# A change to a kernel

A Trainium2 kernel in Tile. Each change is traced through the code before it is run; then its result is given, and at the end why.

## The inputs

From the reference program:

~~~python
D_MODEL = 1024
BATCH = 1
SEQ = 1024
DEPTH = 1
DEC_BATCH = 8
DEC_SEQ = 4
PAST_LEN = 4096
PAGE_SIZE = 128
ATTN_WIDTH = D_MODEL // 2
HEAD_DIM = 64
N_HEADS = ATTN_WIDTH // HEAD_DIM
N_KV_HEADS = 2
GROUP = N_HEADS // N_KV_HEADS
KV_WIDTH = N_KV_HEADS * HEAD_DIM
WINDOW = 128
POOL_WIDTH = D_MODEL - ATTN_WIDTH
POOL_WINDOWS = (2, 4, 8, 16)
N_POOL_GROUPS = len(POOL_WINDOWS)
POOL_GROUP_WIDTH = POOL_WIDTH // N_POOL_GROUPS
POOL_STATE = max(POOL_WINDOWS) - 1
IN_WIDTH = ATTN_WIDTH + 2 * KV_WIDTH + POOL_WIDTH
MIX_WIDTH = ATTN_WIDTH + POOL_WIDTH
D_FF = ((8 * D_MODEL + 3 * 256 - 1) // (3 * 256)) * 256
PLE_DIM = 256
EPS = 1e-6
kernel_name = "hymba_pool_swa_sink_decoder_step"
_drawn_inputs = setup_inputs
def setup_inputs(seed: int = 0) -> dict:
    key = jax.random.key(seed)
    ks = jax.random.split(key, 24)
    f32 = jnp.float32
    def nrm(k, shape, scale):
        return jax.random.normal(k, shape, f32) * scale
    def gain(k, shape):
        return 1.0 + 0.1 * jax.random.normal(k, shape, f32)
    return {
        "x_prompt": nrm(ks[0], (BATCH, SEQ, D_MODEL), 1.0),
        "x_sample": nrm(ks[1], (DEC_BATCH, DEC_SEQ, D_MODEL), 1.0),
        "p_prompt": nrm(ks[2], (DEPTH, BATCH, SEQ, PLE_DIM), 1.0),
        "p_sample": nrm(ks[3], (DEPTH, DEC_BATCH, DEC_SEQ, PLE_DIM), 1.0),
        "cache_k": nrm(ks[4], (DEPTH, DEC_BATCH, WINDOW, N_KV_HEADS, HEAD_DIM), 1.0),
        "cache_v": nrm(ks[5], (DEPTH, DEC_BATCH, WINDOW, N_KV_HEADS, HEAD_DIM), 1.0),
        "state_pool": nrm(ks[6], (DEPTH, DEC_BATCH, POOL_STATE, POOL_WIDTH), 1.0),
        "norm_mix_pre": gain(ks[7], (DEPTH, D_MODEL)),
        "norm_mix_post": gain(ks[8], (DEPTH, D_MODEL)),
        "norm_ffn_pre": gain(ks[9], (DEPTH, D_MODEL)),
        "norm_ffn_post": gain(ks[10], (DEPTH, D_MODEL)),
        "w_in": nrm(ks[11], (DEPTH, D_MODEL, IN_WIDTH), D_MODEL ** -0.5),
        "w_out": nrm(ks[12], (DEPTH, MIX_WIDTH, D_MODEL), MIX_WIDTH ** -0.5),
        "attn_sinks": nrm(ks[13], (DEPTH, N_HEADS), 0.5),
        "w_pool": nrm(ks[14], (DEPTH, N_POOL_GROUPS, POOL_GROUP_WIDTH, POOL_GROUP_WIDTH), POOL_GROUP_WIDTH ** -0.5),
        "pool_scale": gain(ks[15], (DEPTH, POOL_WIDTH)),
        "w_gate": nrm(ks[16], (DEPTH, D_MODEL, D_FF), D_MODEL ** -0.5),
        "w_up": nrm(ks[17], (DEPTH, D_MODEL, D_FF), D_MODEL ** -0.5),
        "w_down": nrm(ks[18], (DEPTH, D_FF, D_MODEL), D_FF ** -0.5),
        "w_ple": nrm(ks[19], (DEPTH, PLE_DIM, D_MODEL), PLE_DIM ** -0.5),
        "w_ple_gate": nrm(ks[20], (DEPTH, D_MODEL, D_MODEL), D_MODEL ** -0.5),
    }
def setup_inputs(seed=0):
    import zlib
    import numpy as np
    out = dict(_drawn_inputs(seed))
    spreads = {}
    factors = {'attn_sinks': 8.0}
    for name, (base, spread) in spreads.items():
        noise = np.random.default_rng([zlib.crc32(name.encode()), seed]).standard_normal(out[name].shape)
        drawn = base * np.exp(spread * noise) if base else spread * noise
        out[name] = __import__('jax').numpy.asarray(drawn.astype(out[name].dtype))
    for name, factor in factors.items():
        out[name] = (out[name] * factor).astype(out[name].dtype)
    return out
~~~

## The kernel

This version passes the check below. Parts that the changes do not touch are left out, as marked.

~~~python
from contextlib import ExitStack
import numpy as np
import concourse.bass as bass
import concourse.tile as tile
from concourse import mybir
from concourse._compat import with_exitstack
from concourse.masks import make_identity
F32 = mybir.dt.float32
F32R = mybir.dt.float32r
AF = mybir.ActivationFunctionType
ALU = mybir.AluOpType
AX = mybir.AxisListType
NOSYNC = mybir.DependencyInfo(mybir.DependencyClass.NoSync, mybir.DependencyReason.DATA)
P = 128
D = 1024
KC = D // P
SEQ = 1024
NDEC, DSEQ = 8, 4
T = SEQ + NDEC * DSEQ
G = 3
N = T // G
NS = (N,) * G
OFF = tuple(N * g for g in range(G + 1))
NX = N
TB = 3
WIN = 128
NB = SEQ // WIN
PW = (2, 4, 8, 16)
PST = 15
FFC = 22
SLAB = 2
NSLAB = FFC // SLAB
QN = T // 4
HN = 2 * QN
PITCH = 320
PIECE = 160
PARTS = {0: ((1, 0, 0, 352),), 1: ((0, 352, 0, 176), (1, 352, 176, 176)), 2: ((0, 0, 0, 352),)}
FIRST = 14
LOOK = 4
PLE = 256
EPS = 1e-6
NEG = -1.0e30
UPRE = 16
UEXT = PST + DSEQ
ULEN = UPRE + SEQ + NDEC * UEXT
W_PAIRS = 4
W_RAW = 3
ROWS = 11
WARM = 9
A_SLOTS = 28
@with_exitstack
def trunk_kernel(
    ctx: ExitStack,
    tc: tile.TileContext,
    x,
    p,
    w_in,
    w_out_a,
    w_out_b,
    w_pool,
    w_gu,
    w_dn,
    w_pg,
    w_ple,
    gains,
    pscale,
    sink_p,
    sink_d,
    masks,
    dmask,
    pfix,
    ck,
    cv,
    st,
    y_o,
    kp_o,
    vp_o,
    pp_o,
    ks_o,
    vs_o,
    vn_o,
    ps_o,
):
    nc = tc.nc
    te, ve, se, ge = nc.tensor, nc.vector, nc.scalar, nc.gpsimd
    cpool = ctx.enter_context(tc.tile_pool(name="cpool", bufs=1))
    wpool = ctx.enter_context(tc.tile_pool(name="wpool", bufs=1))
    apool = ctx.enter_context(tc.tile_pool(name="apool", bufs=1))
    spool = ctx.enter_context(tc.tile_pool(name="spool", bufs=2))
    singles = ExitStack()
    psum = [singles.enter_context(tc.tile_pool(name="psum", bufs=8, space=bass.MemoryType.PSUM))]
    dpool = ctx.enter_context(tc.tile_pool(name="dpool", bufs=1, space=bass.MemoryType.DRAM))
    cnt = [0]
    def nm(s):
        cnt[0] += 1
        return f"{s}{cnt[0]}"
    def act_tile(shape, dt=F32, s="a"):
        return apool.tile(shape, dt, tag="a", bufs=A_SLOTS, name=nm(s))
    def half(g, dt=F32, s="h"):
        return act_tile([P, 4, NS[g]], dt, s)
    pinned = [False]
    def mt(out, src):
        ins = te.transpose(out, src, ident)
        if pinned[0]:
            tc.keep_in_program_order(ins)
    def mm(*args, **kw):
        ins = te.matmul(*args, **kw)
        if pinned[0]:
            tc.keep_in_program_order(ins)
    early = []
    def pair():
        if early:
            return early.pop(0)
        return psum[0].tile([P, 2, 512], F32, tag="p", name=nm("b"))
    def bank():
        return psum[0].tile([P, 512], F32, tag="b", name=nm("b"))
    def tmp(n, s="t", dt=F32):
        return spool.tile([P, n], dt, tag="row", bufs=ROWS, name=nm(s), padded_shape=[P, HN])
    def row(s="r"):
        return tmp(HN, s).rearrange("p (i n) -> p i n", n=QN)
    def runs(dt=F32, s="f"):
        return act_tile([P, 4, PITCH], dt, s)[:, :, :QN]
    def by_chunk(a):
        return a.rearrange("p (c i) n -> p c i n", i=2)
    def const(shape, src=None, s="c", dt=F32):
        t = cpool.tile(shape, dt, name=nm(s))
        if src is not None:
            nc.scalar.dma_start(t, src)
        return t
    gn = const([P, 4, KC])
    xr = {(0, 0): half(0, s="xr")}
    for dst, src in ((xr[0, 0][:, 0, :], x[:, 0, OFF[0] : OFF[1]]), (gn, gains)):
        tc.keep_in_program_order(nc.scalar.dma_start(dst, src))
    psc, skp, skd = const([P, 4]), const([P, 8]), const([P, 2])
    ident = const([P, P])
    make_identity(nc, ident)
    ones = const([P, P])
    ge.memset(ones, 1.0)
    mean_r = const([P, P], dt=F32R)
    ge.tensor_scalar(mean_r, ones, 1.0 / D, None, op0=ALU.mult)
    epst = const([P, 1])
    ge.memset(epst, EPS)
    plan = []
    fixed = [False]
    kept = [False]
    def keep(ins):
        if kept[0]:
            tc.keep_in_program_order(ins)
        return ins
    def fix(ins):
        if fixed[0]:
            tc.keep_in_program_order(ins)
    def split(hi, lo, src, alone=False):
        fix(ve.tensor_copy(hi, src) if alone else se.copy(hi, src))
        fix(ve.tensor_tensor(lo, src, hi.bitcast(F32), op=ALU.subtract))
    raws, pairs = {}, {}
    in_a = set()
    queued = []
    def queue(ins):
        if queued and queued[0] is not None:
            tc.add_manual_dep(ins.ins, queued[0], NOSYNC, reason="order of loads")
        if queued:
            queued[0] = ins.ins.name
    def w_load(j):
        if j >= len(plan) or j in raws:
            return
        src, shape = plan[j]
        t = act_tile(shape) if j in in_a else wpool.tile(shape, F32, tag="wr", bufs=W_RAW, name=nm("wr"))
        queue(keep(nc.sync.dma_start(t, src)))
        raws[j] = t
    def w_tile(shape, s):
        return wpool.tile(shape, F32R, tag="wp", bufs=2 * W_PAIRS, name=nm(s))
    def w_split(j, home=None):
        if j >= len(plan) or j in pairs:
            return
        w_load(j)
        shape = plan[j][1]
        hi, lo = (home(shape, F32R) if home else w_tile(shape, s) for s in ("wh", "wl"))
        split(hi, lo, raws[j])
        pairs[j] = (hi, lo)
    def weights(j, ahead=W_PAIRS - 1):
        for i in range(j, j + ahead + 1):
            w_split(i)
            w_load(i + 1)
        return pairs[j]
    def add_plan(src, shape):
        plan.append((src, shape))
        return len(plan) - 1
    U0 = [add_plan(w_in[6 + c], [P, KC, P]) for c in range(4)]
    WK = add_plan(w_in[0], [P, KC, P])
    WV = add_plan(w_in[1], [P, KC, P])
    WQ = [add_plan(w_in[2 + c], [P, KC, P]) for c in range(4)]
    WOP = [add_plan(w_out_a[1, j], [P, 4, 256]) for j in range(2)]
    WOA, WO = [], []
    for _ in range(2):
        WOA.append([add_plan(w_out_a[0, j], [P, 4, 256]) for j in range(2)])
        WO.append([None] * 4 + [add_plan(w_out_b[m], [P, KC, P]) for m in range(4)])
    ITEMS = []
    def item(kind, *js):
        ITEMS.append((kind, js))
        return len(ITEMS) - 1
    def direct_item(src, shape):
        return item("direct", add_plan(src, shape))
    def row_plan(c, i):
        return add_plan(w_gu[c, i], [P, KC, P])
    AHEAD = [(c, (0,)) for c in range(FIRST)]
    AHEAD += [(c, (1,)) for c in range(FIRST)]
    AHEAD += [(c, (0, 1)) for c in range(FIRST, FFC)]
    WA = [item("direct", row_plan(c, 0)) for c, _ in AHEAD]
    WG = []
    for c in range(FFC):
        jg, ju = row_plan(c, 0), row_plan(c, 1)
        in_a.add(ju)
        WG.append((jg, ju))
    SETS = [list(range(i, min(i + 2, NSLAB))) for i in range(0, NSLAB, 2)]
    DOWN = ("P1", "P2", "S2", "S3", "P4", "S1", "S4")
    PLAIN = {"P1": "11", "P2": "12", "P4": "22"}
    DFORM = ("S3", "S1", "S2", "S4")
    OPERAND = {"P1": "B11", "P2": "B21", "P4": "T4", "S2": "T2", "S3": "T3", "S1": "T1", "S4": "B22"}
    WDN = {}
    down_d = [dpool.tile([P, len(ps), 4, 512], F32, name=nm("dd")) for ps in SETS]
    def down_quarter(q, e):
        ps = SETS[e]
        r, c = int(q[1]) - 1, int(q[0]) - 1
        return w_dn[ps[0] : ps[0] + len(ps), c, :, r, :].rearrange("s p n -> p s n")
    for k in DOWN:
        for e, ps in enumerate(SETS):
            if k in PLAIN:
                src = down_quarter(PLAIN[k], e)
# ... lines 230 to 232 left out
    PAIRS = ((5, 4), (7, 6), (1, 0), (3, 2))
    FORMS = ("S2", "S4", "S3", "S1")
    LATE = ("S4", "S1", "S2", "S3", "P4")
    gate_d = [dpool.tile([P, 4, 2, 512], F32, name=nm("gd")) for _ in range(4)]
# ... lines 237 to 242 left out
    for k in LATE:
        for n, (a, b) in enumerate(PAIRS):
            if k == "P4":
                W2[k, a] = item("half", add_plan(w_pg[b][:, 4:8, :], [P, 4, P]), 0)
# ... lines 247 to 250 left out
    def plans(kind, js):
        return () if kind == "loaded" else js[:1] if kind == "half" else js
    def half_tile(j, k):
        t = w_tile([P, KC, P], "w2")
        hl = t[:, 0:4, :], t[:, 4:8, :]
        split(*hl, raws[j][:, k : k + 4, :])
        return hl
    def need(k, ahead=LOOK):
        for i in range(len(made), max(k + 1, min(k + ahead + 1, until[0]))):
            kind, js = ITEMS[i]
            if kind == "loaded":
                made[i] = w_tile([P, 2, 512], "wf")
                queue(nc.sync.dma_start(made[i].bitcast(F32), js[0]))
                continue
            for j in plans(kind, js):
                w_load(j)
            if kind == "direct":
                w_split(js[0], act_tile if i == WE[1] else None)
                made[i] = pairs[js[0]]
            else:
                made[i] = half_tile(*js)
            for kind, js in ITEMS[i + 1 : min(i + 3, until[0])]:
                for j in plans(kind, js):
                    w_load(j)
        return made[k]
    now, dve = [0.0], [0.0]
    chains = []
    share = [0.6]
    def step(ch):
        try:
            load, wait = next(ch[0])
        except StopIteration:
            chains.remove(ch)
            return
        dve[0] = max(dve[0], now[0]) + load / share[0]
        ch[1] = dve[0] + wait
    def turn(n):
        now[0] += n
        for ch in [ch for ch in chains if ch[2]] or list(chains):
            while ch in chains and ch[1] <= now[0]:
                step(ch)
    def chain(steps, wait=0, alone=False):
        chains.append([steps, now[0] + wait, alone])
    def finish(ch_list):
        for ch in ch_list:
            for _ in ch[0]:
                pass
            chains.remove(ch)
    divide = [0]
    def gemm(ps, ops, start=True, stop=True, onto=False):
        last = len(ops) - 1
        kw = dict(skip_group_check=True) if onto else {}
        start = start and not onto
        for i, (wh, wl, xh, xl) in enumerate(ops):
            divide[0] -= divide[0] > 1
            if divide[0] == 1 and not (start and i == 0):
                divide[0] = 0
                for cols in (slice(0, PIECE), slice(PIECE, ps.shape[-1])):
                    mm(ps[:, cols], wh, xh[:, cols], start=False, stop=False, **kw)
            else:
                mm(ps, wh, xh, start=start and i == 0, stop=False, **kw)
            mm(ps, wh, xl, start=False, stop=False, **kw)
            mm(ps, wl, xh, start=False, stop=stop and i == last, **kw)
            turn(3 * ps.shape[-1] / N)
    def ops8(w, xs):
        wh, wl = w
        return [
            (wh[:, k, :], wl[:, k, :], xs[k // 4][0][:, k % 4, :], xs[k // 4][1][:, k % 4, :])
            for k in range(KC)
        ]
    ordered = [True]
    def order(ins):
        if ordered[0]:
            tc.keep_in_program_order(ins)
    summed = []
    def rstd_steps(acc, wait=8, refine=10):
        n = acc.shape[1]
        hl = [tmp(n, "hl", F32R) for _ in range(2)]
        order(se.copy(hl[0], acc))
        order(ve.tensor_tensor(hl[1], acc, hl[0].bitcast(F32), op=ALU.subtract))
        summed.append(n)
        yield 4, wait
        if n == HN:
            ps = pair()[:, :, :QN]
            two = [ps[:, i, :] for i in range(2)]
        else:
            ps = bank()[:, :n]
            two = [ps]
        m = n // len(two)
        for i, v in enumerate(two):
            for h in range(2):
                mm(v, mean_r, hl[h][:, i * m : (i + 1) * m], start=h == 0, stop=h == 1)
        sq, low = tmp(n, "sq"), tmp(n, "lw")
        def like_ps(a):
            return a.rearrange("p (i n) -> p i n", n=m) if len(two) > 1 else a
        order(se.activation(like_ps(acc), ps, AF.Abs_reciprocal_sqrt, bias=epst))
        order(se.activation(sq, acc, AF.Square))
        order(se.activation(low, acc, AF.Identity, scale=-0.5))
        yield 0, refine
        order(ve.scalar_tensor_tensor(like_ps(sq), ps, epst, like_ps(sq), op0=ALU.add, op1=ALU.mult))
        order(ve.scalar_tensor_tensor(acc, sq, 3.0, low, op0=ALU.subtract, op1=ALU.mult))
        return acc
    def acc_tile(g):
        return tmp(NS[g], "acc")
    def sum_halves(sqs, g, pin=lambda ins: ins):
        a, b = sqs
        add = pin(ve.tensor_tensor(a, a, b, op=ALU.add))
        if g == 1:
            order(add)
        pin(ve.tensor_tensor(a[:, 0:2, :], a[:, 0:2, :], a[:, 2:4, :], op=ALU.add))
        acc = acc_tile(g)
        pin(ve.tensor_tensor(acc, a[:, 0, :], a[:, 1, :], op=ALU.add))
        return acc
    def bc4(r):
        return r.unsqueeze(1).to_broadcast([P, 4, r.shape[1]])
    def load(dst, src):
        tc.keep_in_program_order(nc.sync.dma_start(dst, src))
    tc.keep_in_program_order(se.activation(const([P, 1]), epst, AF.Abs_reciprocal_sqrt))
    warm = bank()
    for _ in range(WARM):
        te.matmul(warm[:, :P], ones, ones, start=True, stop=True)
    def x_load(g, h, cuts=(0, 4)):
        if (g, h) not in xr:
            xr[g, h] = half(g, s="xr")
        for a, b in zip(cuts, cuts[1:]):
            load(xr[g, h][:, a:b, :], x[:, 4 * h + a : 4 * h + b, OFF[g] : OFF[g + 1]])
    xs, acc1, r1 = [[None] * 2 for _ in range(G)], [None] * G, [None] * G
    def x_operand(g, h, behind=False):
        t = xr[g, h]
        hi, lo = half(g, F32R), half(g, F32R)
        for c in range(4):
            gc = gn[:, 0, 4 * h + c : 4 * h + c + 1]
            fix(se.activation(hi[:, c, :], t[:, c, :], AF.Identity, scale=gc))
            ins = ve.scalar_tensor_tensor(
                lo[:, c, :], t[:, c, :], gc, hi[:, c, :].bitcast(F32), op0=ALU.mult, op1=ALU.subtract
            )
            (order if behind else fix)(ins)
        xs[g][h] = hi, lo
    def x_square(g, h):
        t = xr[g, h]
        fix(se.activation(t, t, AF.Square))
        return t
    def fixing(ins):
        fix(ins)
        return ins
    def x_squares(g, done=()):
        sqs = [*done] + [x_square(g, h) for h in range(len(done), 2)]
        acc1[g] = sum_halves(sqs, g, fixing)
    def u_load(c, h):
        j = U0[c]
        if h == 0:
            shape = plan[j][1]
            raws[j] = act_tile(shape) if c == 3 else wpool.tile(shape, F32, tag="wr", bufs=W_RAW, name=nm("wr"))
        load(raws[j][:, 4 * h : 4 * h + 4, :], plan[j][0][:, 4 * h : 4 * h + 4, :])
    def u_split(c, h):
        j = U0[c]
        if h == 0:
            pairs[j] = w_tile(plan[j][1], "wh"), w_tile(plan[j][1], "wl")
        split(*(t[:, 4 * h : 4 * h + 4, :] for t in pairs[j]), raws[j][:, 4 * h : 4 * h + 4, :], (c, h) == (0, 0))
    u_load(0, 0)
    x_load(0, 0, (1, 2, 4))
# ... lines 412 to 434 left out
    wpl = wpool.tile([P, 4, P], F32, tag="wr", bufs=W_RAW, name="wpl")
    nc.sync.dma_start(wpl, w_pool)
    mixp, mixa = [None] * G, [None] * G
    def mix_tiles(g):
        return half(g, F32R, "mh"), half(g, F32R, "ml")
# ... lines 440 to 448 left out
    def toks(a, g):
        lo, hi = UPRE + OFF[g], UPRE + min(SEQ, OFF[g + 1])
        parts = [(a[:, lo:hi], slice(0, hi - lo))]
        if hi - lo < NS[g]:
            d = a[:, UPRE + SEQ : ULEN].rearrange("p (b t) -> p b t", t=UEXT)
            parts.append((d[:, :, PST:], slice(hi - lo, NS[g])))
        return parts
    def like(a, v):
        return a.rearrange("p (b t) -> p b t", t=DSEQ) if len(v.shape) == 3 else a
    us, ups = [], {}
    for c in range(4):
        ue = act_tile([P, ULEN])
        ge.memset(ue[:, 0:UPRE], 0.0)
        us.append(ue)
    def u_decode(c):
        return us[c][:, UPRE + SEQ : ULEN].rearrange("p (b t) -> p b t", t=UEXT)
    def u_prod(c, g, h):
        if h == 0:
            ups[c, g] = bank()
        ps = ups[c, g][:, : NS[g]]
        wh, wl = pairs[U0[c]]
        xh, xl = xs[g][h]
        for k in range(4):
            mm(ps, wh[:, 4 * h + k, :], xh[:, k, :], start=h == 0 and k == 0, stop=False)
            if g == h == 0:
                mm(ps, wl[:, 4 * h + k, :], xh[:, k, :], start=False, stop=False)
                mm(ps, wh[:, 4 * h + k, :], xl[:, k, :], start=False, stop=False)
            else:
                mm(ps, wh[:, 4 * h + k, :], xl[:, k, :], start=False, stop=False)
                mm(ps, wl[:, 4 * h + k, :], xh[:, k, :], start=False, stop=h == 1 and k == 3)
    def u_evict(c, g):
        for v, cols in toks(us[c], g):
            ve.tensor_tensor(v, like(ups[c, g][:, cols], v), like(r1[g][:, cols], v), op=ALU.mult)
    def u_norm(steps, g):
        try:
            next(steps)
        except StopIteration as e:
            r1[g] = e.value
# ... lines 487 to 529 left out
    def u_pool(c):
# ... lines 531 to 533 left out
        s = ue
        two = [act_tile([P, ULEN]) for _ in range(min(2, c + 1))]
        for sh in range(c + 1):
            k = 1 << sh
            s2 = two[sh % 2]
            lo = 2 * k - 1
            ge.tensor_tensor(s2[:, lo:ULEN], s[:, lo:ULEN], s[:, lo - k : ULEN - k], op=ALU.add)
# ... lines 541 to 549 left out
    def u_mix(c):
        for g in range(G):
            ps = bank()
            hi, lo = mixp[g][0][:, c, :], mixp[g][1][:, c, :]
            gemm(ps[:, : NS[g]], [(wplh[:, c, :], wpll[:, c, :], hi, lo)])
            gc = psc[:, c : c + 1]
            se.activation(hi, ps[:, : NS[g]], AF.Identity, scale=gc)
            ve.scalar_tensor_tensor(lo, ps[:, : NS[g]], gc, hi.bitcast(F32), op0=ALU.mult, op1=ALU.subtract)
    qm = act_tile([P, NDEC * P + 4 * NDEC * DSEQ], s="qm")
    ge.memset(qm, 0.0)
    qkv = [act_tile([P, T]) for i in range(2)]
    for i, j in enumerate([WK, WV, *WQ]):
        w = weights(j)
        if i < 4:
            qkv.append(act_tile([P, T]))
        dst = qkv[i]
        for g in range(G):
# ... lines 567 to 577 left out
    QS = P + DSEQ
# ... lines 579 to 591 left out
        ps = bank()
# ... lines 593 to 600 left out
    ps = bank()
# ... lines 602 to 605 left out
        at = lo_tok
# ... lines 607 to 617 left out
    def softmax(t, nh, scale, sk, nsk):
        mx = spool.tile([P, nh], F32, tag="mx", name=nm("mx"))
        ve.tensor_reduce(mx, t, axis=AX.X, op=ALU.max)
        nmx = spool.tile([P, nh], F32, tag="nmx", name=nm("nmx"))
        ve.scalar_tensor_tensor(nmx, mx, -scale, nsk, op0=ALU.mult, op1=ALU.min)
        es = spool.tile([P, nh], F32, tag="es", name=nm("es"))
        ve.tensor_tensor(es, sk, nmx, op=ALU.add)
        se.activation(es, es, AF.Exp)
        sm = spool.tile([P, nh], F32, tag="sm", name=nm("sm"))
# ... lines 627 to 634 left out
    def m4(i, n=4):
        return am[:, i, :].unsqueeze(1).to_broadcast([P, n, WIN])
    def v4(a):
        return a.rearrange("p (c k) -> p c k", k=WIN)
    def scores(b):
# ... lines 640 to 655 left out
        for kv in range(2):
            tk = t[:, 4 * kv : 4 * kv + 4, :]
            if b:
                for i in range(2):
                    two = both[kv][i].rearrange("p (c w k) -> p c w k", w=2, k=WIN)
                    th = tk[:, 2 * i : 2 * i + 2, :]
                    se.copy(th, two[:, :, 0, :])
                    ve.copy_predicated(th, m4(0, 2).bitcast(mybir.dt.int32), two[:, :, 1, :])
            else:
                ve.tensor_tensor(tk, v4(both[kv][0]), m4(1), op=ALU.add)
# ... lines 666 to 682 left out
    def values(b, parts):
        ptx, pty = parts
        heads = [(slice(64 * kv, 64 * kv + 64), slice(4 * kv, 4 * kv + 4)) for kv in range(2)]
        if not b:
            o = bank()
            for cols, hs in heads:
# ... lines 689 to 691 left out
        os2 = [bank() for _ in range(2)]
        halves = [slice(0, 64), slice(64, P)]
        for cols, hs in heads:
            for o, qs in zip(os2, halves):
                mm(o[cols, :256], vmix[:, b, cols], ptx[:, hs, qs], start=True, stop=False)
        for kv, (cols, hs) in enumerate(heads):
            for i in range(2):
                lo = (i + kv) % 2
                qs = halves[lo]
                mm(os2[lo][cols, :256], vtok[qs, b - 1 + lo, cols], pty[qs, hs, qs], start=False, stop=True)
        for o, qs in zip(os2, halves):
            put(o, b * WIN + qs.start, 64)
    ckt = act_tile([P, NDEC, WIN])
    cvt = act_tile([P, NDEC, P])
    NK = WIN + NDEC * DSEQ
# ... lines 707 to 710 left out
    def dscores():
        t = act_tile([P, 2, NK])
        kvs = [(kv, slice(64 * kv, 64 * kv + 64), bank()) for kv in range(2)]
        for b in range(NDEC):
            for _, rows, ps in kvs:
                mm(ps[:, :WIN], qm[rows, b * P : (b + 1) * P], ckt[rows, b, :], start=b == 0, stop=b == NDEC - 1)
        for _, rows, ps in kvs:
            mm(ps[:, WIN:NK], qd[rows], kT[rows, SEQ:], start=True, stop=True)
        for kv, _, ps in kvs:
            ve.tensor_tensor(t[:, kv, :], ps[:, :NK], dmt[:, kv, :], op=ALU.add)
        softmax(t, 2, 0.125, skd, nskd)
        return t
    def dturned(t):
        pt = act_tile([P, 4, P])
        ps = bank()
        for kv in range(2):
            mt(ps[:, kv * P : (kv + 1) * P], t[:, kv, :WIN])
            mt(ps[: NDEC * DSEQ, (2 + kv) * P : (3 + kv) * P], t[:, kv, WIN:])
        two = ps.rearrange("p (k r) -> p k r", r=P)
        ve.tensor_copy(pt[:, 0:2, :], two[:, 0:2, :])
        ve.tensor_copy(pt[: NDEC * DSEQ, 2:4, :], two[: NDEC * DSEQ, 2:4, :])
        return pt
    def dvalues(pt, o):
        heads = [slice(64 * kv, 64 * kv + 64) for kv in range(2)]
        for kv, cols in enumerate(heads):
            mm(o[cols, :P], vdec[:, cols], pt[: NDEC * DSEQ, 2 + kv, :], start=True, stop=False)
        by_b = lambda a: a.rearrange("p (c b j) -> p c b j", c=4, j=DSEQ)
        for b in range(NDEC):
            for kv, cols in enumerate(heads):
                mm(
                    by_b(o[cols, :P])[:, :, b, :],
# ... lines 742 to 746 left out
    def out_pool(m, g):
        wh, wl = weights(WOP[m // 2], 1)
        cols = slice((m % 2) * P, (m % 2 + 1) * P)
        ps = bank()
        hi, lo = mixp[g]
        gemm(ps[:, : NS[g]], [(wh[:, k, cols], wl[:, k, cols], hi[:, k, :], lo[:, k, :]) for k in range(4)])
        se.copy(ys[g][0][:, m, :], ps[:, : NS[g]])
    acc = [acc_tile(g) for g in range(G)]
    def squares_into(acc_g, src, first):
        if first:
            se.activation(acc_g, src, AF.Square)
        else:
            sq = tmp(src.shape[-1], "sq")
            se.activation(sq, src, AF.Square)
            ve.tensor_tensor(acc_g, acc_g, sq, op=ALU.add)
    def out_attn(m, g):
        wh, wl = weights(WOA[g != 2][m // 2], 1)
        cols = slice((m % 2) * P, (m % 2 + 1) * P)
        ps = bank()
        hi, lo = mixa[g]
        gemm(ps[:, : NS[g]], [(wh[:, k, cols], wl[:, k, cols], hi[:, k, :], lo[:, k, :]) for k in range(4)])
        yv = ys[g][0][:, m, :]
        ve.tensor_tensor(yv, yv, ps[:, : NS[g]], op=ALU.add)
        squares_into(acc[g], yv, m == 0)
        se.activation(yv, yv, AF.Identity, scale=gn[:, 1, m : m + 1])
    def out_proj(m, g):
        w = weights(WO[g != 2][m], 0)
        ps = bank()
        if ys[g][1] is None:
            ys[g][1] = half(g, s="y")
        gemm(ps[:, : NS[g]], ops8(w, [mixa[g], mixp[g]]))
        se.activation(ys[g][1][:, m - 4, :], ps[:, : NS[g]], AF.Identity, scale=gn[:, 1, m : m + 1])
        squares_into(acc[g], ps[:, : NS[g]], False)
    fill = [(out_pool, m, g) for m in range(4) for g in (2, 0, 1)]
    fill += [(out_attn, m, 2) for m in range(4)] + [(out_proj, m, 2) for m in range(4, KC)]
    def filler(n):
        for _ in range(n):
            if fill:
                f, *at = fill.pop(0)
                f(*at)
    blocks = [5, 6, 7, 0, 1, 2, 3, 4]
# ... lines 788 to 820 left out
    x1d = [[dpool.tile([P, 4, HN], F32, name=nm("x1d")) for _ in range(2)] for _ in range(2)]
    raw = [[None] * 2 for _ in range(2)]
    fx, ready = {}, set()
    def ffn_steps(g):
# ... lines 825 to 834 left out
        for h in range(2):
            for b, to, lo, n in PARTS[g]:
                nc.sync.dma_start(x1d[b][h][:, :, to : to + n], x1[g][h][:, :, lo : lo + n])
            for c in range(4):
                k = 4 * h + c
                for b, to, lo, n in PARTS[g]:
                    if raw[b][h] is None:
                        raw[b][h] = [runs(s="fr") for _ in range(2)]
                    while n:
                        i, at = to // QN, to % QN
                        m = min(n, QN - at)
                        ve.scalar_tensor_tensor(
                            raw[b][h][c // 2][:, 2 * (c % 2) + i, at : at + m],
# ... lines 848 to 869 left out
        def sums(out, a, b):
            for t in range(2):
                ve.tensor_tensor(out[t], a[t], b[t], op=ALU.subtract)
        def keep(key, src):
            to[key] = [[runs(F32R, "fh") for _ in range(2)] for _ in range(2)]
            for t in range(2):
                split(to[key][0][t], to[key][1][t], src[t])
# ... lines 877 to 889 left out
    def operand(key, i=None):
        while (key not in fx) if i is None else ((key, i) not in ready):
            step(chains[0])
        return fx[key]
# ... lines 894 to 903 left out
    for m in range(4, KC):
        out_proj(m, 0)
        need(0, m - 4)
    chain(ffn_steps(0), 19)
    share[0] = 0.6
    spilled = {}
    evens = []
    def stage(key, pair_, src):
        spilled[key, pair_] = dpool.tile([P, 2, QN], F32, name=nm("xd"))
        keep(nc.sync.dma_start(spilled[key, pair_], src))
    def chunk_put(c, h0, h1):
        def sub(out, a, b):
            keep(ve.tensor_tensor(out, a, b, op=ALU.subtract))
        pair_, slot = c // SLAB, c % SLAB
        if slot == 0:
            stage("B11", pair_, h0)
            yield
            t1 = row("t1")
            sub(t1, h1, h0)
            stage("T1", pair_, t1)
            evens[:] = t1, h1
            return
        t1, b12 = evens
        stage("B21", pair_, h0)
        stage("B22", pair_, h1)
        yield
        t2, t4 = row("t2"), row("t4")
        sub(t2, h1, t1)
        stage("T2", pair_, t2)
        sub(t4, h0, t2)
        stage("T4", pair_, t4)
        sub(b12, h1, b12)
        stage("T3", pair_, b12)
    def quarter_sums(a1, a2):
        a11, a12, a21, a22 = a1[:, 0:4, :], a1[:, 4:8, :], a2[:, 0:4, :], a2[:, 4:8, :]
        for out, a, b, op in (
            (a22, a21, a22, ALU.add),
            (a21, a11, a21, ALU.subtract),
            (a11, a22, a11, ALU.subtract),
            (a12, a12, a11, ALU.subtract),
        ):
            keep(ge.tensor_tensor(out, a, b, op=op))
    w_forms = {}
    def w_raws(c):
        if c < FFC:
            for j in WG[c]:
                w_load(j)
    def w_half(c):
        if c < FFC:
            w_forms[c] = {"P4": half_tile(WG[c][1], 4)}
    def w_split2(c, i):
        if c < FFC:
            hl = w_tile([P, KC, P], "sh"), w_tile([P, KC, P], "sl")
            split(*hl, raws[WG[c][i]])
            for h, k in enumerate((("S2", "S4"), ("S3", "S1"))[i]):
                w_forms[c][k] = quarter(hl, h)
    def ops4(w, x, i):
        at = [(k // 2, 2 * (k % 2) + i) for k in range(4)]
        return [
            (w[0][:, k, :], w[1][:, k, :], x[0][t][:, j, :], x[1][t][:, j, :]) for k, (t, j) in enumerate(at)
        ]
    def product(w, x, onto=None, between=None):
        ps = pair()[:, :, :QN] if onto is None else onto
        for i in range(2):
            gemm(ps[:, i, :], ops4(w, x, i), onto=onto is not None)
            if between and i == 0:
                between()
        return ps
    def add(out, a, b, op=ALU.add):
        keep(ve.tensor_tensor(out, a, b, op=op))
    def quarter(w, h):
        return tuple(t[:, 4 * h : 4 * h + 4, :] for t in w)
    p_d = [dpool.tile([P, 2, 2, QN], F32, name=nm("pd")) for _ in range(FFC)]
    second = []
    lag = [0]
    def ahead(w, c, i):
        lag[0] += 1
        if lag[0] in (10, 28):
            divide[0] = 1
        while len(second) > (4 if lag[0] < 5 else 1):
            second.pop(0)()
        wg = need(w)
        ps = bank()[:, :QN]
        gemm(ps, ops4(quarter(wg, 0), operand("B11", i), i))
        st = row("st")
        fix(se.copy(st[:, 0, :], ps))
        def rest():
            gemm(ps, ops4(quarter(wg, 1), operand("B21", i), i), onto=True)
            fix(se.copy(st[:, 1, :], ps))
            nc.sync.dma_start(p_d[c][:, :, i, :], st)
        second.append(rest)
    parts = {}
    def part_load(c):
        if c < FFC:
            parts[c] = act_tile([P, 2, 2, QN], s="p")
            keep(nc.sync.dma_start(parts[c], p_d[c]))
    sums = []
    def sums_on(n=1):
        if not sums:
            sums.append(down_sums())
        for _ in range(n):
            next(sums[0], None)
    unput = []
    flow = {}
    def chunk(c):
        kept[0] = fixed[0] = True
        p = parts.pop(c)
        p1, c11 = p[:, 0], p[:, 1]
        w = w_forms.pop(c)
        w_raws(c + 2)
        part_load(c + 1)
        if c + 1 < FFC:
            quarter_sums(*(raws[j] for j in WG[c + 1]))
        put = iter(())
        if unput:
            last, h0, h1, c12 = unput.pop()
            keep(se.activation(c12, c12, AF.Silu))
        keep(se.activation(c11, c11, AF.Silu))
        s2 = product(w["S2"], operand("T2"))
        if c:
            add(h1, h1, c12, ALU.mult)
            put = chunk_put(last, h0, h1)
            next(put, None)
        add(p1, p1, s2)
        sums_on(2 + c % 2)
        for _ in put:
            pass
        if c == 1:
            divide[0] = 1
        u4 = row("u4")
        add(u4, p1, product(w["S4"], operand("B22")))
        u3 = row("u3")
        add(u3, p1, product(w["S3"], operand("T3")))
        if c == FFC - 2:
            sums_on(4 * NSLAB)
        if c == FFC - 1:
            need(WDN["P1", 0], 0)
        w_split2(c + 1, 0)
        c21 = row("c21")
        add(c21, u3, product(w["P4"], operand("T4")))
        add(c21, c21, c11, ALU.mult)
        if c == FFC - 1:
            for n in range(2):
                x_split(n)
        w_split2(c + 1, 1)
        w_half(c + 2)
        if c == FFC - 1:
            x_split(2)
        p5 = product(w["S1"], operand("T1"))
        add(u3, u3, p5)
        add(u4, u4, p5)
        unput.append((c, c21, u3, u4))
        if c == FFC - 1:
            need(WDN["P1", 1], 0)
            x_split(3)
            keep(se.activation(u4, u4, AF.Silu))
            add(u3, u3, u4, ALU.mult)
            unput[:] = [chunk_put(c, c21, u3)]
# ... lines 1062 to 1064 left out
    x2d = [[dpool.tile([P, 4, HN], F32, name=nm("x2d")) for _ in range(2)] for _ in range(2)]
    pls = [None] * 2
    acc3 = [None] * 2
    def by_row(a):
        return a.rearrange("p (i n) -> p i n", n=QN)
    def half_squares(o):
        sqs = [runs(s="sq") for _ in range(2)]
        for sq, y in zip(sqs, o):
            se.activation(sq, y, AF.Square)
        add(sqs[0], sqs[0], sqs[1])
        return sqs[0]
    def folded(b, sq):
        acc3[b] = tmp(HN, "acc")
        add(by_row(acc3[b]), sq[:, 0:2, :], sq[:, 2:4, :])
    def ple_operand(b):
        hi, lo = runs(F32R, "pl"), runs(F32R, "pl")
        for k in range(2):
            pr = row("pr")
            nc.sync.dma_start(pr, by_row(p[:, k, HN * b : HN * (b + 1)]))
            v = slice(2 * k, 2 * k + 2)
            split(hi[:, v, :], lo[:, v, :], pr)
        pls[b] = hi, lo
    def x2_load(b, h):
        x2[b][h] = [runs(s="x2") for _ in range(2)]
        for t in range(2):
            src = x1d[b][h][:, 2 * t : 2 * t + 2, :].rearrange("p c (i n) -> p (c i) n", n=QN)
            nc.sync.dma_start(x2[b][h][t], src)
    def x2_make(b, h, t, r):
        y, xt = os_[b][h][t], x2[b][h][t]
        for j in range(2):
            m = 4 * h + 2 * t + j
            v = y[:, 2 * j : 2 * j + 2, :]
            ve.scalar_tensor_tensor(v, v, gn[:, 3, m : m + 1], by_row(r), op0=ALU.mult, op1=ALU.mult)
        add(xt, xt, y)
    def x2_put(b, h, t):
        dst = x2d[b][h][:, 2 * t : 2 * t + 2, :].rearrange("p c (i n) -> p (c i) n", n=QN)
        ins = nc.sync.dma_start(dst, x2[b][h][t])
        if queued[0] is not None:
            tc.add_manual_dep(ins.ins, queued[0], NOSYNC, reason="order of loads")
    def operand_tiles(key):
        e7[key] = [[runs(F32R, "eh") for _ in range(2)] for _ in range(2)]
    def operand_split(key, t, src):
        split(e7[key][0][t], e7[key][1][t], src)
    def gate_sums(n):
        two = []
        for m in PAIRS[n]:
            t = act_tile([P, KC, P], s="ws")
            nc.sync.dma_start(t, w_pg[m])
            two.append(t)
        yield
        quarter_sums(*two)
        yield
        for j, t in enumerate(two):
            hl = [act_tile([P, 2, 512], F32R, "ws") for _ in range(2)]
            split(*hl, t.rearrange("p (f k) n -> p f (k n)", f=2))
            yield
            for h, v in enumerate(hl):
                nc.sync.dma_start(gate_d[n][:, 2 * j : 2 * j + 2, h, :], v.bitcast(F32))
            yield
    def down_sums():
        def slab(s):
            if s < NSLAB:
                for c in range(2):
                    t = act_tile([P, 2, 512], s="ds")
                    keep(nc.sync.dma_start(t, w_dn[s, c]))
                    held.append(t)
        held = []
        slab(0)
        for s in range(NSLAB):
            y, x = held
            del held[:]
            dst = down_d[s // 2][:, s % 2]
            for i, (out, a, b, op) in enumerate(
                (
                    (x[:, 1], x[:, 0], x[:, 1], ALU.add),
# ... lines 1140 to 1150 left out
            keep(nc.sync.dma_start(dst[:, 2:4], y))
    e7 = {}
    xops = {}
    got, halved = {}, set()
    def x_get(upto):
        for n in range(len(DOWN) * NSLAB):
            if n <= upto:
                x_load(n)
                x_split(n)
    def x_load(n):
        if n not in got:
            k, c = DOWN[n // NSLAB], n % NSLAB
            got[n] = runs(F32R, "xo")
            queue(keep(nc.sync.dma_start(got[n][:, 2:4, :].bitcast(F32), spilled[OPERAND[k], c])))
    def x_split(n):
        if n not in halved:
            t = got[n]
            halved.add(n)
            split(t[:, 0:2, :], t[:, 2:4, :], t[:, 2:4, :].bitcast(F32))
            xops[n] = t
    def down(k, banks, onto=False, ends=None, order_=(0, 1, 2, 3), behind=None, far=6, groups=((0,), (1,), (2,), (3,), (4, 5))):
        n0 = DOWN.index(k) * NSLAB
        for es in groups:
            ops = []
            for e in es:
                for i, c in enumerate(SETS[e]):
                    x_get(n0 + c + far)
                wh, wl = need(WDN[k, e], 2)
                if (k, e) in (("P1", 1), ("S1", 2)):
                    divide[0] = 1
                for i, c in enumerate(SETS[e]):
                    ops.append((c, wh[:, i, :], wl[:, i, :], xops.pop(n0 + c)))
            for j in order_:
                cols = slice(j * P, (j + 1) * P)
                if banks[j] is None:
                    banks[j] = pair()[:, :, :QN]
                for c, wh, wl, t in ops:
                    for q in range(2):
                        gemm(
                            banks[j][:, q, :],
                            [(wh[:, cols], wl[:, cols], t[:, q, :], t[:, 2 + q, :])],
                            c == 0,
                            c == NSLAB - 1,
                            onto=onto,
                        )
                if 5 in es:
                    ends(j, banks[j])
                if behind:
                    behind(es[0], j)
            if es[-1] == 1:
                kept[0] = fixed[0] = False
    def out_half():
        return [runs(s="o") for _ in range(2)]
    def at_j(o, j):
        return o[j // 2][:, 2 * (j % 2) : 2 * (j % 2) + 2, :]
    for n, (w, (c, qs)) in enumerate(zip(WA, AHEAD)):
        left = len(WA) - n
        for i in qs:
            ahead(w, c, i)
            if left == 1 and i == 0:
                fixed[0] = True
                w_split2(0, 0)
        if left == 5:
            w_raws(0)
        if left == 4:
            w_half(0)
            quarter_sums(*(raws[j] for j in WG[0]))
        if left == 2:
            w_raws(1)
            part_load(0)
    w_split2(0, 1)
    while second:
        second.pop(0)()
    fixed[0] = False
    w_half(1)
    singles.close()
    psum[0] = ctx.enter_context(tc.tile_pool(name="pairs", bufs=4, space=bass.MemoryType.PSUM))
    early[:] = [pair(), pair()]
    for c in range(FFC):
        if c == FFC - 1:
            until[0] = len(ITEMS)
            dn = [plans(*ITEMS[WDN["P1", e]])[0] for e in range(3)]
            kept[0] = True
            w_load(dn[0])
            for n in range(4):
                x_load(n)
            w_load(dn[1])
            for n in range(4, 6):
                x_load(n)
            w_load(dn[2])
            kept[0] = False
        chunk(c)
    kept[0] = fixed[0] = True
    share[0] = 0.5
    queued[:] = [None]
    gates_at = [0]
    gates = (x for n in range(4) for x in gate_sums(n))
    def gates_on(e, j):
        if e == 1 and j == 0 and unput:
            for _ in unput.pop():
                pass
        gates_at[0] += j == 3
        if j == 3 and gates_at[0] > 2:
            next(gates, None)
    def squares_end(o, b):
        def end(v):
            sq = row("sq")
            se.activation(sq, v, AF.Square)
            add(by_row(acc3[b]), by_row(acc3[b]), sq)
        return end
    u = out_half()
    banks = [None] * 4
    down("P1", banks, ends=lambda j, ps: se.copy(at_j(u, j), ps), behind=gates_on)
    os_[0][0] = c11 = out_half()
    down("P2", banks, onto=True, ends=lambda j, ps: se.copy(at_j(c11, j), ps), behind=gates_on)
    folded(0, half_squares(c11))
    down("S2", [None] * 4, ends=lambda j, ps: add(at_j(u, j), at_j(u, j), ps), behind=gates_on)
    u3 = out_half()
    down("S3", [None] * 4, ends=lambda j, ps: add(at_j(u3, j), at_j(u, j), ps), behind=gates_on)
    ple_operand(0)
    os_[0][1] = c21 = out_half()
    def c21_end(j, ps):
        v = at_j(c21, j)
        add(v, at_j(u3, j), ps)
        squares_end(c21, 0)(v)
    down("P4", [None] * 4, ends=c21_end, far=4, behind=gates_on)
    for _ in gates:
        pass
    norm = rstd_steps(acc3[0])
    se.activation(tmp(1), epst, AF.Abs_reciprocal_sqrt)
    ordered[0] = True
    next(norm)
    def alpha_steps(r):
        for h in range(2):
            operand_tiles(f"B{h + 1}1")
            for t in range(2):
                x2_make(0, h, t, r)
                yield 34, 0
                operand_split(f"B{h + 1}1", t, x2[0][h][t])
                yield 16, 0
                x2_put(0, h, t)
    def norm_behind(e, j):
        if e == 0 and j == 0:
            for h in range(2):
                x2_load(0, h)
        if e == 0 and j == 1:
            next(norm)
        if e == 0 and j == 2:
            try:
                next(norm)
            except StopIteration as x:
                ordered[0] = False
                chain(alpha_steps(x.value), 0)
    def s1_end(j, ps):
        for o in (u3, u):
            add(at_j(o, j), at_j(o, j), ps)
    down("S1", [None] * 4, ends=s1_end, behind=norm_behind, far=4, groups=((0, 1), (2,), (3,), (4, 5)))
    os_[1] = [u, u3]
    folded(1, half_squares(u3))
    def u_end(j, ps):
        if chains:
            finish(list(chains))
        v = at_j(u, j)
        add(v, v, ps)
        squares_end(u, 1)(v)
    down("S4", [None] * 4, ends=u_end, far=4)
    def embed(w, m, b, halves=(0, 1)):
        ph, pl = pls[b]
        wh, wl = need(w, 2)
        cols = slice((m % 4) * P, (m % 4 + 1) * P)
        pp = pair()[:, :, :QN]
        for i in halves:
            gemm(pp[:, i, :], [(wh[:, k, cols], wl[:, k, cols], ph[:, 2 * k + i, :], pl[:, 2 * k + i, :]) for k in range(2)])
        return pp
    def x2_row(m, b):
        t = row("xm")
        nc.sync.dma_start(t, by_row(x2d[b][m // 4][:, m % 4, :]))
        return t
    LAST = ((slice(0, 1), slice(0, QN)),), tuple((slice(1, 2), slice(c, c + QN // 2)) for c in (0, QN // 2))
    WHOLE = ((slice(0, 2), slice(0, QN)),)
    def ple_end(gate, xm, pp, m, b, pieces=WHOLE, onto=None, sg=None):
        sg = row("sg") if sg is None else sg
        for at in pieces:
            at = (slice(None), *at)
            g = gate[at]
            if onto is not None:
                add(onto[at], onto[at], g)
                g = onto[at]
            se.activation(sg[at], g, AF.Sigmoid)
        pp = pp() if callable(pp) else pp
        for at in pieces:
# ... lines 1342 to 1346 left out
    def two_rows(s):
        t = runs(s=s)
        return t[:, 0:2, :], t[:, 2:4, :]
# ... lines 1350 to 1402 left out
    def on(n=1):
        for _ in range(n):
            next(beta, None)
    on()
    u2 = {}
    for a, _ in PAIRS:
        ps = product(need(W1[a][0], 6), e7["B11"])
# ... lines 1410 to 1416 left out
        def between():
            on()
            divide[0] = 3
        if not first:
            on()
        product(need(W1[a][1], 6), e7["B21"], ps, between if first else None)
# ... lines 1423 to 1426 left out
    for k in LATE:
        for g in range(2):
            for i in range(2):
                a, b = PAIRS[2 * g + i]
                w = need(W2[k, a], 5)
                if k != "P4":
                    w = [w[:, h].rearrange("p (k n) -> p k n", n=P) for h in range(2)]
                last = k == LATE[-1] and g == i == 1
                key = {"S4": "B22", "P4": "T4"}.get(k, "T" + k[1])
                if not last:
                    ps = product(w, e7[key])
                if k == "S4":
# ... lines 1439 to 1458 left out
                else:
                    xm = x2_row(b, 0)
                    if not last:
                        ple_end(ps, xm, embed(WE[b // 4], b, 0), b, 0, onto=u2[a])
                        on()
                        continue
                    sg = row("sg")
                    for h, pieces in enumerate(LAST):
                        ps = pair()[:, :, :QN]
                        gemm(ps[:, h, :], ops4(w, e7[key], h))
                        ple_end(ps, xm, lambda: embed(WE[b // 4], b, 0, (h,)), b, 0, pieces, u2[a], sg)
                on()
    on(20)
TOKENS = np.r_[2 * N : T, N : N + N // 2, 0:N, N + N // 2 : 2 * N]
_OUTS = [
# ... lines 1474 to 1482 left out
def _layout(i):
    f = lambda a: np.asarray(a, dtype=np.float32) if not isinstance(a, np.ndarray) else a
    i = {k: f(v) for k, v in i.items()}
    tok = lambda a, s, c: np.concatenate([a.reshape(-1, c), s.reshape(-1, c)]).reshape(T, c // P, P).transpose(2, 1, 0)
# ... lines 1487 to 1490 left out
    tiles = lambda w: w.reshape(w.shape[0] // P, P, w.shape[1] // P, P).transpose(2, 1, 0, 3)
# ... lines 1492 to 1524 left out
def kernel(**inputs):
# ... lines 1526 to 1529 left out
    for name, a in _layout(inputs).items():
        arrays[f"in_{name}_dram"] = a
        args.append(nc.dram_tensor(f"in_{name}_dram", a.shape, mybir.dt.from_np(a.dtype), kind="ExternalInput").ap())
    for name, shape in _OUTS:
        args.append(nc.dram_tensor(f"out_{name}_dram", shape, F32, kind="ExternalOutput").ap())
    with tile.TileContext(nc) as tc:
        trunk_kernel(tc, *args)
    r = _run(nc, [arrays], core_ids=[0])
# ... lines 1538 to 1552 left out
~~~

## The check

Each version is built for the chip and then run in the instruction-level simulator with its race detector on. The run must end, and the outputs must be finite and agree with the reference within bounds. A version can fail by a data race, a semaphore race, a deadlock, NaN or inf, wrong values, a read of memory that it has not written, or a refusal by the build. The simulator fills memory that was never written with NaN and refuses most reads of bytes that still belong to an earlier tile. Tile gives a tile its slot at its first write; tiles of one tag take their slots in the order in which the code first writes them, while other ready work may be reordered; a deadlock over slots is found when the kernel is built.

## Change 1, to the kernel above

~~~diff
--- before.py
+++ after.py
@@ -88,7 +88,8 @@
     apool = ctx.enter_context(tc.tile_pool(name="apool", bufs=1))
     spool = ctx.enter_context(tc.tile_pool(name="spool", bufs=2))
     singles = ExitStack()
-    psum = [singles.enter_context(tc.tile_pool(name="psum", bufs=8, space=bass.MemoryType.PSUM))]
+    sums2 = [ctx.enter_context(tc.tile_pool(name="pairs0", bufs=2, space=bass.MemoryType.PSUM))]
+    sums2.append(singles.enter_context(tc.tile_pool(name="psum", bufs=4, space=bass.MemoryType.PSUM)))
     dpool = ctx.enter_context(tc.tile_pool(name="dpool", bufs=1, space=bass.MemoryType.DRAM))
     cnt = [0]
     def nm(s):
@@ -107,13 +108,20 @@
         ins = te.matmul(*args, **kw)
         if pinned[0]:
             tc.keep_in_program_order(ins)
-    early = []
+    spot, halves, narrow = [0], [], [False]
+    def two(pool):
+        return pool.tile([P, 2, 512], F32, tag="p", name=nm("b"))
     def pair():
-        if early:
-            return early.pop(0)
-        return psum[0].tile([P, 2, 512], F32, tag="p", name=nm("b"))
+        spot[0] += 1
+        return two(sums2[spot[0] // 2 % 2])
     def bank():
-        return psum[0].tile([P, 512], F32, tag="b", name=nm("b"))
+        spot[0] += 0 if halves else 1
+        if not halves and (narrow[0] or spot[0] % 6 > 3):
+            halves.append(two(sums2[0]))
+            return halves[0][:, 0, :]
+        if halves:
+            return halves.pop()[:, 1, :]
+        return sums2[1].tile([P, 512], F32, tag="b", name=nm("b"))
     def tmp(n, s="t", dt=F32):
         return spool.tile([P, n], dt, tag="row", bufs=ROWS, name=nm(s), padded_shape=[P, HN])
     def row(s="r"):
@@ -976,6 +984,7 @@
     p_d = [dpool.tile([P, 2, 2, QN], F32, name=nm("pd")) for _ in range(FFC)]
     second = []
     lag = [0]
+    NARROW = 36
     def ahead(w, c, i):
         lag[0] += 1
         if lag[0] in (10, 28):
@@ -983,6 +992,7 @@
         while len(second) > (4 if lag[0] < 5 else 1):
             second.pop(0)()
         wg = need(w)
+        narrow[0] = lag[0] > NARROW
         ps = bank()[:, :QN]
         gemm(ps, ops4(quarter(wg, 0), operand("B11", i), i))
         st = row("st")
@@ -1224,8 +1234,8 @@
     fixed[0] = False
     w_half(1)
     singles.close()
-    psum[0] = ctx.enter_context(tc.tile_pool(name="pairs", bufs=4, space=bass.MemoryType.PSUM))
-    early[:] = [pair(), pair()]
+    sums2[1] = ctx.enter_context(tc.tile_pool(name="pairs1", bufs=2, space=bass.MemoryType.PSUM))
+    spot[0] = 1
     for c in range(FFC):
         if c == FFC - 1:
             until[0] = len(ITEMS)
~~~

### Trace

1. The diff, hunk by hunk.
   - Pools: `psum` (8 banks) becomes `pairs0` (2 two-bank tiles, held by `ctx`) and `psum` (4 one-bank tiles, held by `singles`).
   - Allocators: `pair()` picks a pool by `spot[0] // 2 % 2`. `bank()` hands out single tiles or the two halves of a `pairs0` tile.
   - `NARROW = 36` is added, and `narrow[0] = lag[0] > NARROW` is set in `ahead`.
   - Switch: the `pairs` pool of 4 and the `early` list go. `pairs1` with 2 tiles replaces `psum`, and `spot[0] = 1`.

2. Space. One bank is 2 KiB per partition, and `[P, 2, 512]` F32 is 4 KiB, or two banks. Before the switch: 2*2 + 4 = 8 banks. After it: 2*2 + 2*2 = 8. The Trainium skill's PSUM page gives 8 banks, so both phases fit exactly. `pairs1` opens after `singles.close()`, so it can take the four banks of `psum`.

3. Names. Does a later binding shadow `halves` or `two`? `halves = [slice(0, 64), slice(64, P)]` is inside `values`, and `embed` has `halves` as a parameter; both are local. The printed `two = ...` lines are inside `rstd_steps`, `u_pool`, `dturned`, `scores` and `gate_sums`, also local. No printed trunk-level line rebinds either name. Trunk-level lines 567-617 are partly left out and are not judged.

4. `bank()` by hand. `spot` 1, 2, 3 give singles. 4 gives a pair's half 0, and the next call its half 1 with `spot` unchanged. 5 does the same with the second pair. 6 to 9 give singles, and 10 the first pair's slot again. That is eight banks per cycle, as before, but a pair slot comes free only when both halves are done. Each half is a whole bank, so a `start=True` matmul in one half clears no bits of the other: the PSUM page bounds the zero region to the bank holding the output. Accumulation in the two halves stays independent.

5. `ahead` by hand. `AHEAD` makes 14 + 14 + 16 = 44 calls. At lag 4, up to four banks are open. At lag 5 the loop pops three. From then on only calls n-1 and n are open at an allocation. Lags 37 to 44 use `pairs0` only. If a tile holds 37 and 38 and the next 39 and 40, lag 41 wants the first slot. By then `second.pop(0)()` has run 38's second gemm and copy, and 39's too. With the other parity, lag 40 wants the slot of 36 and 37, and 37 was popped at lag 39. Neither parity blocks. A norm bank from `ffn_steps` may interleave; those lines are partly left out. The u and attention phases have left-out lines as well, and nothing is claimed of their peak.

6. `pair()` after the switch. `spot` becomes 2, 3, 4, 5, 6, 7, so `spot // 2 % 2` is 1, 1, 0, 0, 1, 1. The pool sequence has period four, two tiles from each. Any four consecutive pairs therefore fit exactly. The fifth falls in the pool of the first, and needs one of that pool's two slots to be released. With the former pool of four, a fifth pair could take whichever of the four came free. That freedom is lost, so the question is whether any place releases pairs out of order.

7. `chunk`. `product(w["S2"])` is read by `add(p1, p1, s2)`; S4, S3, P4 and S1 are each read by an add before four further pairs are allocated. No block here. In `down("P1", banks, ...)` four pairs are open, two from each pool, and P2 continues in them with `onto=True`. S2, S3 and P4 each allocate four new ones; the new pair j meets the old pair j, whose `ends` precedes it in the code. These pass too.

8. `down("S1", [None] * 4, ends=s1_end, behind=norm_behind, ..., groups=((0, 1), (2,), (3,), (4, 5)))`. `norm = rstd_steps(acc3[0])` was advanced once beforehand, to `yield 4, wait`, with no PSUM yet. `acc3[0]` is `tmp(HN, "acc")`, so `n == HN` holds and the next advance runs `ps = pair()[:, :, :QN]`. By hand, in group (0, 1):
   - j = 0: `banks[0]` is pair k.
   - j = 1: `banks[1]` is pair k+1; then `behind(0, 1)` runs `next(norm)`, and the norm's pair is k+2.
   - j = 2: `banks[2]` is pair k+3; then `next(norm)` issues the last read of pair k+2 and ends.
   - j = 3: `banks[3]` is pair k+4.

9. Slots for k+4. It belongs to the pool of k. If the sequence from k is X, X, Y, Y, X, then X holds `banks[0]` and `banks[1]`, while the finished norm pair is in Y. If it is X, Y, Y, X, X, then X holds `banks[0]` and `banks[2]`, and the norm pair is again in Y. Pair k+2 is in the other pool for every phase, so the value of `spot` does not matter. The free slot is always in the wrong pool. Before the change, `banks[3]` took the norm's slot.

10. Can X be released otherwise? Its two tiles are read only by `ends(j, banks[j])`, under `if 5 in es`, which is group (4, 5), after groups 2 and 3 add to them. The release needs those later matmuls. Could they be moved ahead of `banks[3]`'s first write? They read weights of sets 4 and 5. `w_split` makes a hi and a lo in tag `wp`, which has `2 * W_PAIRS` = 8 slots. With such hi/lo items (the lines building the S1 items are partly left out, but `wh, wl = need(...)` takes two operands), six sets need 12 tiles. Sets 0 and 1 hold four until `banks[3]`'s group-0 matmuls have read them; sets 2 and 3 take the other four and are read by `banks[3]` as well. Sets 4 and 5 then cannot get slots. The cycle is: `banks[3]` needs a slot of X, X needs group (4, 5), group (4, 5) needs weights, and the weights need `banks[3]`'s matmuls.

11. Remaining places: `down("S4", ...)` and the final loops, which use `product`, `embed` and a second norm; `beta_steps` is left out. They come later and do not alter the finding.

12. Weighing. Space, zero regions and the `ahead` rotation hold on the printed lines. The fault is in S1: five pairs are allocated, only the third released, and the fifth is tied to a pool whose two tiles stay open. It follows for each phase of `spot`, and the weight slots close the route by reordering. The forecast is a deadlock over PSUM slots, which the build should find.

Verdict before the run: it deadlocks (chance of passing: 5 in 100).

### Result

The version deadlocked.

~~~text
DeadlockException: Deadlock detected!
Tile wh1419_10515 (needed by I-10517, InstTensorCopy from kernel.py::162) is waiting for a slot of tag 'wp' of pool 'wpool' (bufs=8); all of that tag's slots are held by wh1376_10236, wh1380_10246, wh1394_10360, wh1399_10374, wl1377_10237, wl1381_10247, wl1395_10361, wl1400_10375.
Tile b1412_10475 (needed by I-10476, InstMatmult from kernel.py::108) is waiting for a slot of tag 'p' of pool 'pairs0' (bufs=2); all of that tag's slots are held by b1402_10380, b1407_10413.
Tile wr1426_10582 (needed by I-10583, InstDMACopy from kernel.py::177) is waiting for a slot of tag 'wr' of pool 'wpool' (bufs=3); all of that tag's slots are held by wr1396_10364, wr1401_10378, wr1421_10519.
If the tiles on a line above must be live at the same time, raise bufs= for their tag or give some of them another tag.
  line 1545, in kernel: with tile.TileContext(nc) as tc:
~~~

## Trying a fix

Steps 8 to 10 found this fault. In the message, `pairs0` is pool X: `b1402` and `b1407` are `banks[0]` and `banks[1]`, and `b1412` is `banks[3]`. The `wp` line is the weight side of step 10. A repair must send `banks[3]` to the norm's pool.

~~~diff
--- before.py
+++ after.py
@@ -1306,4 +1306,5 @@
         if e == 0 and j == 1:
             next(norm)
+            spot[0] -= 1
         if e == 0 and j == 2:
             try:
~~~

The printed pair calls put `spot` at 128 and 129 for `banks[0]` and `banks[1]`, and 130 for the norm. After the step back, `banks[2]` and `banks[3]` get 130 and 131, both in `pairs1`, so `banks[3]` takes the norm's slot once it is read. S4 then starts on four tiles already read. Space is unchanged. The risk is the left-out `beta_steps`: its norm may meet two held pairs of one pool. A pass is likely. Chance of passing: 84 in 100.

The patched version passed the check.

The run confirms that the patch clears the deadlock in the build and that the outputs pass; the patched version was not run on a chip. The patch cures the fault: the norm's slot now serves `banks[3]`. Both pools of the change stay, and only the rotation after the norm shifts by one. The sentence before the run that a repair must send `banks[3]` to the norm's pool is too strict: that is one repair, and a single pool of four, as before the change, also gives `banks[3]` a slot. Had `banks[0]` and `banks[1]` come from different pools, `banks[2]` would meet the norm's pool full until the norm is read.

## Why change 1 failed

The rule is in the message: tiles of one tag that must live together have to fit that tag's `bufs`, and each pool counts its own. Four open banks and one passing norm pair need the slot freed early to lie in the pool of the next allocation. Before the change one pool of four accepted whichever slot came free, so `banks[3]` could take the norm's.

On a chip. The build stops while the instructions are being ordered, so no program exists and nothing reaches a chip.

The trace in hindsight. Steps 8 to 10 decided it, and they hold: five pairs, the released third in the other pool, and the `wp` slots closing the way round. The message settles the phase that step 9 left open: X, X, Y, Y, X. Step 10 took hi/lo items for S1 although the lines building them are partly left out, and the message bears that out. Step 5 left the `ffn_steps` banks open and step 11 left `beta_steps`; the patched version passed the whole check, so neither blocks in the order that it uses.

To carry over. When one PSUM pool is split into two chosen by a counter, list each allocation made while other tiles stay open, and check that the pool that the next tile is assigned to has a free slot or gets one from a tile that is released early. Then check whether the weight slots let the holders' last readers run first.
